# A change to a kernel

A Trainium2 kernel in raw Bass. Each change is traced through the code before it is run; then its result is given, and at the end why.

## The inputs

From the reference program:

~~~python
D_MODEL = 1024
BATCH = 1
SEQ = 512
DEPTH = 2
H_A = 8
NOPE = 64
ROPE_D = 32
V_A = 64
Q_LORA = 256
KV_LORA = 128
W_A = H_A * V_A
H_B = 8
HD_B = 64
W_B = H_B * HD_B
H_C = 8
HD_C = 64
W_C = H_C * HD_C
DECAY_LORA = 64
AAA_LORA = 64
MV_LORA = 32
SHIFT_COLS = 3 * W_C + DECAY_LORA + AAA_LORA
ROPE_THETA = 10000.0
Q_BLOCK = 128
RWKV_DECAY_SCALE = 0.606531
GN_EPS = 64e-5
EPS = 1e-6
NEG_INF = -1e30
IN_SIZES = (Q_LORA, KV_LORA, ROPE_D, W_A,
            W_B, W_B, W_B, H_B, W_B,
            SHIFT_COLS, W_C,
            3 * D_MODEL)
IN_COLS = sum(IN_SIZES)
RWKV_SIZES = (W_C, W_C, W_C, DECAY_LORA, AAA_LORA)
A_WIDTH = 512
A_CONV = 3
B_WIDTH = 512
B_CONV = 31
C_HEADS = 8
C_HEAD_DIM = 64
IDX_HEADS = 8
IDX_DIM = 32
TOPK_MAX = 256
DIFF_HEADS = 4
DIFF_HEAD_DIM = 64
NUM_BUCKETS = 32
MAX_DISTANCE = 128
N_ATTN_HEADS = C_HEADS + DIFF_HEADS
N_GROUPS = 4
EXPERTS_PER_GROUP = 8
N_EXPERTS = N_GROUPS * EXPERTS_PER_GROUP
TOP_E = 2
D_EXPERT = 512
MOE_BLOCK = 128
def setup_inputs(seed=0):
    out = dict(first_inputs(seed))
    for name, value in second_inputs(seed + 1).items():
        if name != "x":
            out[name + "_2"] = value
    return out
def setup_inputs(seed=0):
    import zlib
    import numpy as np
    out = dict(_drawn_inputs(seed))
    spreads = {}
    factors = {'mla_qa_g': 8.0,
     'mla_kva_g': 8.0,
     'mla_q_g': 8.0,
     'mla_knope_g': 8.0,
     'mla_krope_g': 8.0,
     'fox_q_g': 8.0,
     'fox_k_g': 8.0,
     'rwkv_k_k': 3.587,
     'rwkv_lnx_g': 4.075,
     'rwkv_lnx_b': 4.476,
     'ab_conv_b_bias_2': 8.0,
     'ab_ln_g_2': 14.773,
     'ab_ln_b_2': 64.0,
     'diff_lam_2': 2.983,
     'diff_norm_g_2': 15.286,
     'moe_br_g_2': 64.0,
     'moe_br_e_2': 64.0,
     'rel_bias_2': 3.773,
     'norm_g_2': 2.727,
     'ada_b_2': 3.682}
    for name, (base, spread) in spreads.items():
        noise = np.random.default_rng([zlib.crc32(name.encode()), seed]).standard_normal(out[name].shape)
        drawn = base * np.exp(spread * noise) if base else spread * noise
        out[name] = jnp.asarray(drawn.astype(out[name].dtype))
    for name, factor in factors.items():
        out[name] = (out[name] * factor).astype(out[name].dtype)
    return out
~~~

## The kernel

This version passes the check below. Parts that the changes do not touch are left out, as marked.

~~~python
from contextlib import ExitStack, nullcontext, contextmanager
import numpy as np
import concourse.bass as bass
from concourse import mybir
F32 = mybir.dt.float32
I32 = mybir.dt.int32
ALU = mybir.AluOpType
ACT = mybir.ActivationFunctionType
AX = mybir.AxisListType
P = 128
SEQ = 512
TILES = SEQ // P
D = 1024
DC = D // P
DEPTH = 2
BANK = 512
# ... lines 17 to 21 left out
WC = W // P
# ... lines 23 to 28 left out
CH = 64
NCH = SEQ // CH
SUB = 16
COL = {}
# ... lines 33 to 35 left out
    COL[_name] = _at
# ... lines 37 to 40 left out
        self.sem, self.base, self.total = sem, 0, 0
    def at(self, n):
        return self.sem, self.base + n
    def inc(self, n=1, times=1):
        self.total += n * times
        return self.sem, n
class Chip:
    def __init__(self, nc, ctx):
        self.nc, self.ctx = nc, ctx
        self.free, self.made = [], 0
        self.dirty, self.cleared = [], []
        self.bank = [ctx.enter_context(nc.psum_tensor(f"bank{i}", [P, BANK], F32)) for i in range(8)]
    def name_tables(self, t):
        self.ident, self.causal_add, self.ones, self.head_ones = t["ident"], t["causal_add"], t["ones"], t["head_ones"]
        self.chunk_masks = t["chunk_masks"].rearrange("p (n t) -> p n t", n=4)
        self.sub_lower, self.sub_upper, self.off_sub = t["sub_lower"], t["sub_upper"], t["off_sub"]
        self.before, self.block_starts, self.numbers, self.number = t["before"], t["block_starts"], t["numbers"], t["number"]
# ... lines 58 to 60 left out
    def sb(self, name, shape, dt=F32):
        return self.ctx.enter_context(self.nc.sbuf_tensor(name, shape, dt))
    def new_count(self):
        self.made += 1
        return Count(self.ctx.enter_context(self.nc.semaphore(f"count{self.made}")))
# ... lines 66 to 68 left out
            def _(sp):
                for c in self.dirty:
                    sp.sem_clear(c.sem)
        self.cleared, self.dirty = self.dirty + self.cleared, []
# ... lines 73 to 76 left out
        st = Stage(self, name)
# ... lines 78 to 85 left out
class Stage:
    serial = 0
    def __init__(self, chip, name):
        self.chip, self.name, self.counts = chip, name, []
        Stage.serial += 1
        self.id = Stage.serial
    def sb(self, name, shape, dt=F32):
        return self.ctx.enter_context(self.chip.nc.sbuf_tensor(f"{name}_{self.id}", shape, dt))
    def count(self, name, fresh=False):
# ... lines 95 to 104 left out
    def chain(self, eng, name):
        c, n = self.count(name), [0]
        def link(ins):
            n[0] += 1
            ins.then_inc(*c.inc())
            eng.wait_ge(*c.at(n[0]))
        return link
def gemm(chip, name, loads, jobs, slots=3, stage=None):
# ... lines 113 to 129 left out
        def _(sp):
            for i, load in enumerate(loads):
                if i >= n_slots:
                    sp.wait_ge(*summed.at(last_job[i - n_slots] + 1))
                for n, (dst, src) in enumerate(pieces[i]):
                    sp.dma_start(dst, src).then_inc(*loaded[i % n_slots][n].inc(16))
# ... lines 136 to 155 left out
        def _(act):
            evacuate(act, "act")
        @st.block.vector
        def _(dve):
            evacuate(dve, "dve")
# ... lines 161 to 164 left out
    def fm(self, act_fm, dram, c0, chunks, evac_of, eng="act", after=None):
# ... lines 166 to 184 left out
def over(ap, shape, axis):
    return ap.unsqueeze(axis).to_broadcast(shape)
class Roots:
# ... lines 188 to 194 left out
    def __call__(self, dve, link, ap, ins):
        self.n += 1
        ins.then_inc(*self.asked.inc())
        dve.wait_ge(*self.rooted.at(self.n))
        link(dve.reciprocal(ap, ap))
def group_rms(dve, link, root, out, x, sq, r, n, gain=None):
    shape = list(x.shape)
# ... lines 202 to 209 left out
    shape = [P, TILES, heads, h]
# ... lines 211 to 214 left out
        ins = dve.tensor_tensor(t[i], a, b, ALU.mult)
# ... lines 216 to 218 left out
def norm_to_fm(chip, x, fm, finish, rows=None, normed_tm=None):
    with chip.stage("norm") as st:
# ... lines 221 to 223 left out
        turned, moved = st.count("chunk_transposed"), st.count("chunk_moved")
        root = Roots(st)
        @st.block.scalar
        def _(act):
# ... lines 228 to 230 left out
            for c in range(DC):
                act.wait_ge(*turned.at(c + 1))
                finish(act, fm[:, c, :], chip.bank[c % 4][:, :], c).then_inc(*moved.inc())
        @st.block.vector
        def _(dve):
# ... lines 236 to 238 left out
            for t in range(TILES):
                if rows is None:
                    dve.tensor_scalar(xn[:, t, :], x[:, t, :], ss[:, t:t + 1], None, ALU.mult).then_inc(*normed.inc())
                else:
                    link(dve.scalar_tensor_tensor(xn[:, t, :], x[:, t, :], ss[:, t:t + 1], rows[0], ALU.mult, ALU.mult))
                    dve.tensor_tensor(xn[:, t, :], xn[:, t, :], rows[1], ALU.add).then_inc(*normed.inc())
        @st.block.tensor
        def _(pe):
            pe.wait_ge(*normed.at(TILES))
            for c in range(DC):
# ... lines 249 to 252 left out
                last.then_inc(*turned.inc())
def cols_of(dram, c0, n):
    kc = dram.shape[0] // P
    def load(slot):
        dst = slot[:, 0:kc * n].rearrange("p (k n) -> p k n", k=kc)
        src = dram[:, c0:c0 + n].rearrange("(k p) n -> p k n", p=P)
# ... lines 259 to 276 left out
def copy_to(dst):
    def fn(eng, psum):
        if eng.engine == mybir.EngineType.DVE:
            return eng.tensor_copy(dst, psum)
# ... lines 281 to 287 stand in the diff
        kT = [st.sb(f"kT{i}", [dk, SEQ]) for i in range(2)]
        prob = [st.sb(f"prob{i}", [P, SEQ]) for i in range(4)]
        pT = [st.sb(f"pT{i}", [P, TILES, SEQ]) for i in range(2)]
        nmax, sums = st.sb("nmax", [P, steps]), st.sb("sums", [P, steps])
        if bias is not None:
# ... lines 293 to 295 left out
        turned, qmoved, kmoved = st.count("qk_transposed"), st.count("q_moved"), st.count("k_moved")
# ... lines 297 to 306 left out
        B = chip.bank
        width = [(i + 1) * P if causal else SEQ for i in range(TILES)]
        if bias is not None:
            @st.block.sync
            def _(sp):
                for h in range(heads):
                    if h >= 2:
# ... lines 314 to 319 stand in the diff
                for n, (w, _) in enumerate(side_jobs):
                    if n >= 2:
                        sp.wait_ge(*side_summed.at(n - 1))
                    sp.dma_start(side_w[n % 2][:, :, :], w.rearrange("(k p) n -> p k n", p=P)).then_inc(*side_loaded[n % 2].inc(16))
        @st.block.tensor
        def _(pe):
# ... lines 326 to 334 left out
            def transpose_qk(h):
# ... lines 336 to 341 left out
                last.then_inc(*turned.inc())
# ... lines 343 to 381 left out
        def _(act):
            def move_q(h):
                act.wait_ge(*turned.at(h + 1))
                if h >= 2:
                    act.wait_ge(*scored.at(TILES * (h - 1)))
                act.activation(qT[h % 2][:, :], B[0][0:dk, :], ACT.Copy).then_inc(*qmoved.inc())
            move_q(0)
            for s in range(steps + 2):
# ... lines 390 to 399 left out
                if 0 < s <= steps and s % every == 0 and s // every <= n_side:
                    n = s // every - 1
                    act.wait_ge(*side_summed.at(n + 1))
                    act.activation(side_jobs[n][1], B[7][:, :], ACT.Copy).then_inc(*side_moved.inc())
                if s >= 2:
# ... lines 405 to 409 left out
                    act.activation(pT[h % 2][:, 0:n // P, i * P:(i + 1) * P],
                                   B[4 + s % 2][:, 0:n].rearrange("p (j q) -> p j q", q=P), ACT.Copy).then_inc(*pmoved.inc())
# ... lines 412 to 463 left out
def gate_jobs(fm, w_in, c0, sg):
    return [(w_in[:, c0 + c * P:c0 + (c + 1) * P], sg[:, c, :]) for c in range(DC)]
def merge(chip, sg, o_fm, w_p, merged, first, gate=None):
    work = Work()
    after = None
    if gate is not None:
        h, w_in, c0 = gate
        after = work.fm(h, w_in, c0, DC, lambda c: lambda act, ps: act.activation(sg[:, c, :], ps, ACT.Sigmoid))
    dst = merged if first else sg
# ... lines 473 to 477 left out
            def _(dve):
                dve.tensor_tensor(merged[:, :, :], merged[:, :, :], sg[:, :, :], ALU.add)
def silu_gate(work, fm, dram, c0, gate):
    work.fm(fm, dram, c0, WC, lambda c: lambda act, ps: act.activation(gate[:, c, :], ps, ACT.Silu))
def mla(chip, l, io, par, row, fm, o_fm, sg):
    with ExitStack() as ctx:
        def sb(name, shape):
            return ctx.enter_context(chip.nc.sbuf_tensor(f"mla_{name}_{l}", shape, F32))
        w_in = io["w_in"][l]
# ... lines 487 to 515 left out
                def _(pe):
                    pe.wait_ge(*normed.at(1))
                    for c in range(3):
                        for t in range(TILES):
                            last = pe.transpose(chip.bank[c][:, t * P:(t + 1) * P], low[:, t, c * P:(c + 1) * P], chip.ident)
                        last.then_inc(*turned.inc())
# ... lines 522 to 536 left out
                def pairs_of(t, c):
                    def pairs(w):
                        return [(ckvT[:, 0, t * P:(t + 1) * P], w[:, c * BANK:(c + 1) * BANK])]
                    return pairs
# ... lines 541 to 550 left out
                def _(act):
                    root.serve(act, ss[:, :], QK_A ** -0.5)
                    root.serve(act, ss[:, :])
# ... lines 554 to 564 left out
        attention(chip, "mla_attention", q, k, lambda h, j: v[:, j, h, :], QK_A, head_rows(o_fm), head_rows(gate),
                  side=(fm, gate_jobs(fm, w_in, COL["ga"], sg)))
def fox(chip, l, io, par, row, fm, o_fm, sg):
    DK = HD + 2
    with ExitStack() as ctx:
        def sb(name, shape):
            return ctx.enter_context(chip.nc.sbuf_tensor(f"fox_{name}_{l}", shape, F32))
        w_in = io["w_in"][l]
# ... lines 573 to 577 left out
        with ExitStack() as inner:
            def sbi(name, shape):
                return inner.enter_context(chip.nc.sbuf_tensor(f"fox_{name}_{l}", shape, F32))
# ... lines 581 to 592 left out
            with chip.stage("fox_heads") as st:
                absed, exped, logged = st.count("abs_ready"), st.count("exp_ready"), st.count("log_ready")
                summed, turned = st.count("cumsum_ready"), st.count("cumsum_transposed")
# ... lines 596 to 605 left out
                def _(dve):
# ... lines 607 to 618 left out
                    dve.wait_ge(*turned.at(1))
# ... lines 620 to 625 left out
                def _(pe):
                    pe.wait_ge(*summed.at(1))
                    for t in range(TILES):
                        last = pe.transpose(chip.bank[0][:, t * HEADS:(t + 1) * HEADS], ff[:, 1, t * P:(t + 1) * P],
# ... lines 630 to 636 stand in the diff
    with ExitStack() as ctx:
        def sb(name, shape):
            return ctx.enter_context(nc.sbuf_tensor(f"rwkv_{name}_{l}", shape, F32))
# ... lines 640 to 644 left out
        with ExitStack() as inner:
            def sbi(name, shape):
                return inner.enter_context(nc.sbuf_tensor(f"rwkv_{name}_{l}", shape, F32))
# ... lines 648 to 654 left out
            with chip.stage("rwkv_in") as st:
# ... lines 656 to 679 left out
                def _(act):
                    for n in range(2):
                        act.activation(lead[:, n, 0:1], chip.ident[:, 0:1], ACT.Copy, scale=0.0)
                    for c in range(n_chunks):
# ... lines 684 to 686 left out
                        act.activation(lead[:, c % 2, 1:SEQ + 1], chip.bank[c % 4][:, :], ACT.Copy).then_inc(*moved.inc())
                @st.block.vector
                def _(dve):
                    link = st.chain(dve, "shift_step")
                    diff = st.sb("diff", [P, SEQ])
                    for c in range(n_chunks):
                        dst = r[:, c, :] if c < 4 else k[:, c - 4, :] if c < 8 else vT[:, c - 8, :] if c < 12 else lora
# ... lines 694 to 696 left out
                        ins = dve.scalar_tensor_tensor(dst, diff[:, :], par("mu", c), x[:, 1:SEQ + 1], ALU.mult, ALU.add)
                        ins.then_inc(*freed.inc())
# ... lines 699 to 703 left out
                    def _(dve):
                        dve.tensor_copy(v_first[:, :, :], vT[:, :, :])
# ... lines 706 to 711 left out
                    def _(sp):
                        sp.dma_start(vdown[:, :, :], io["rwkv_v_down"][l - 1].rearrange("(k p) n -> p k n", p=P)
                                     ).then_inc(*vloaded.inc(16))
                        sp.dma_start(vup[:, :], io["rwkv_v_up"][l - 1]).then_inc(*vloaded.inc(16))
# ... lines 716 to 837 left out
            def _(pe):
                pe.wait_ge(*normed.at(1))
                for c in range(WC):
                    for t in range(TILES):
                        last = pe.transpose(chip.bank[c][:, t * P:(t + 1) * P], y[:, t, c * P:(c + 1) * P], chip.ident)
                    last.then_inc(*turned.inc())
            @st.block.scalar
            def _(act):
                root.serve(act, ms[:, 1, :])
                for c in range(WC):
                    act.wait_ge(*turned.at(c + 1))
                    act.activation(ln[:, c, :], chip.bank[c][:, :], ACT.Identity, scale=par("lnx_g", c),
                                   bias=par("lnx_b", c)).then_inc(*scaled.inc())
def rwkv_core(chip, l, left, right, vT, p_end, y):
    nc = chip.nc
    with ExitStack() as ctx:
        def sb(name, shape):
            return ctx.enter_context(nc.sbuf_tensor(f"core_{name}_{l}", shape, F32))
# ... lines 856 to 858 left out
        M, Q, E, X = ([sb(f"{n}{s}", [P, 4, P]) for s in range(2)] for n in ("M", "Q", "E", "X"))
# ... lines 860 to 1027 left out
            def _(pe):
                for n, (products, _) in enumerate(rounds):
                    if n >= 2:
                        pe.wait_ge(*moved.at(n - 1))
                    products(pe, chip.bank[4 * (n % 2):4 * (n % 2) + 4]).then_inc(*done.inc())
            @st.block.vector
            def _(dve):
                link = st.chain(dve, "chunk_step")
                for n, (_, move) in enumerate(rounds):
                    dve.wait_ge(*done.at(n + 1))
                    move(dve, link, chip.bank[4 * (n % 2):4 * (n % 2) + 4]).then_inc(*moved.inc())
# ... lines 1039 to 1045 left out
GROUPS, PER_GROUP = 4, 8
EXPERTS = GROUPS * PER_GROUP
D_EXP = 512
FC = D_EXP // P
SLOTS = 64
ITEMS = 2 * SEQ // SLOTS + EXPERTS + 4
# ... lines 1052 to 1071 left out
            def _(act):
                c = par("c")
                act.activation(cond[:, :, :], over(c, [P, DC, P], 2), ACT.Silu)
# ... lines 1075 to 1096 left out
            def _(dve):
                for n in range(2):
                    s = mod[:, 3 * n + 1, :]
                    dve.scalar_tensor_tensor(s, s, 1.0, gains[:, n, :], ALU.add, ALU.mult)
# ... lines 1101 to 1115 left out
            def _(dve):
                dve.tensor_tensor(x[:, :, :], x[:, :, :], y[:, :, :], ALU.add)
def conv_mixers(chip, io, par, fm, x, gate_row):
    w_in = io["ab_w_in"][0]
    with ExitStack() as ctx:
        def sb(name, shape):
            return ctx.enter_context(chip.nc.sbuf_tensor(f"conv_{name}", shape, F32))
# ... lines 1123 to 1197 left out
        table, before = st.sb("table", [P, 4 * BIAS_HEADS]), st.sb("before", [P, 4 * BIAS_HEADS])
# ... lines 1199 to 1201 left out
        cleared, loaded, ready = st.count("cleared"), st.count("loaded"), st.count("table_ready")
# ... lines 1203 to 1205 left out
        def _(pool):
            pool.memset(table[:, :], 0.0)
            pool.memset(before[:, :], 0.0).then_inc(*cleared.inc())
# ... lines 1209 to 1251 left out
def attn_mixers(chip, io, par, fm, x, gate_row, scratch):
    w_in = io["cd_w_in"][0]
    lambda_init = 0.8 - 0.6 * float(np.exp(-0.3))
    with ExitStack() as ctx:
        def sb(name, shape, dt=F32):
            return ctx.enter_context(chip.nc.sbuf_tensor(f"attn_{name}", shape, dt))
# ... lines 1258 to 1270 left out
        with ExitStack() as outer:
            q, k, v = (outer.enter_context(chip.nc.sbuf_tensor(f"topk_{n}", [P, TILES, HEADS, HD], F32)) for n in "qkv")
            with ExitStack() as inner:
# ... lines 1274 to 1298 left out
                    def _(pe):
                        pe.wait_ge(*loaded.at(64))
                        product(pe, chip.bank[0][:, :], [(wk[:, k, :, :].rearrange("p r n -> p (r n)"), fm[:, k, :]) for k in range(DC)]
                                ).then_inc(*summed.inc())
                    @st.block.scalar
                    def _(act):
                        act.wait_ge(*summed.at(1))
                        act.activation(kiT[:, :], chip.bank[0][:, :], ACT.Copy)
# ... lines 1307 to 1313 left out
                with chip.stage("top_keys") as st:
# ... lines 1315 to 1327 left out
                    def _(act):
                        for n in range(TILES * IDX_HEADS):
                            act.wait_ge(*summed.at(n + 1))
                            if n >= 2:
                                act.wait_ge(*added.at(n - 1))
                            act.activation(rel[n % 2][:, :], chip.bank[n % 4][:, :], ACT.Relu).then_inc(*rectified.inc())
                    @st.block.tensor
                    def _(pe):
                        pe.wait_ge(*rectified.at(TILES * IDX_HEADS))
                    heads_in(("q_c", "k_c", "v_c"), (q, k, v), eng="act", stage=st)
                    @st.block.vector
                    def _(dve):
                        link = st.chain(dve, "top_step")
                        for n in range(TILES * IDX_HEADS):
# ... lines 1342 to 1344 left out
                            dve.scalar_tensor_tensor(masks[:, t, :], rel[n % 2][:, :], wi[:, t, h:h + 1], base, ALU.mult, ALU.add
                                                     ).then_inc(*added.inc())
                            dve.wait_ge(*added.at(n + 1))
# ... lines 1348 to 1356 left out
        with ExitStack() as inner:
            def sbi(name, shape):
                return inner.enter_context(chip.nc.sbuf_tensor(f"diff_{name}", shape, F32))
# ... lines 1360 to 1365 left out
            with chip.stage("diff_out") as st:
# ... lines 1367 to 1372 left out
                def _(sp):
                    sp.dma_start(lam[:, :, :].rearrange("p a d -> p (a d)"), io["diff_lam"].to_broadcast([P, 4 * HD])
                                 ).then_inc(*loaded.inc(16))
                @st.block.scalar
                def _(act):
                    act.wait_ge(*dotted.at(1))
                    act.activation(ex[:, 0:2], ex[:, 0:2], ACT.Exp).then_inc(*exped.inc())
                    for h in range(DIFF_HEADS):
                        root.serve(act, rr[:, h, :], 1.0 - lambda_init)
                @st.block.tensor
                def _(pe):
                    pe.wait_ge(*squared.at(1))
                    for h in range(DIFF_HEADS):
                        pe.matmul(chip.bank[h][:, :], chip.ones, sq[:, h, :], start=True, stop=True).then_inc(*summed.inc())
                @st.block.vector
                def _(dve):
# ... lines 1389 to 1391 left out
                    dve.tensor_reduce(ex[:, 0:2], pr[:, :, :], AX.X, ALU.add).then_inc(*dotted.inc())
# ... lines 1393 to 1399 left out
                    for h in range(DIFF_HEADS):
                        dve.wait_ge(*summed.at(h + 1))
                        root(dve, link, rr[:, h, :], dve.tensor_scalar(rr[:, h, :], chip.bank[h][:, :], 1.0 / DIFF_V, EPS,
                                                                       ALU.mult, ALU.add))
# ... lines 1404 to 1410 stand in the diff
        gemm(chip, "router", [cols_of(io["router_w"][i], 0, n_r)],
             [j[:3] + ("dve",) + j[4:] for j in tm_jobs(0, fm, DC, n_r, 0, n_r, lambda t: copy_to(lg[:, t, :]))])
        with chip.stage("route") as st:
            rb, m = st.sb("rb", [P, n_r]), st.sb("m", [P, 8, TILES])
            a4, g4, t4 = (st.sb(n, [P, TILES, GROUPS]) for n in ("a4", "g4", "t4"))
# ... lines 1416 to 1421 stand in the diff
            @st.block.scalar
            def _(act):
                act.wait_ge(*shifted.at(1))
                act.activation(a4[:, :, :], a4[:, :, :], ACT.Exp).then_inc(*exped.inc())
                act.wait_ge(*shifted.at(2))
                act.activation(m[:, 3, :], m[:, 3, :], ACT.Exp).then_inc(*exped.inc())
            @st.block.vector
            def _(dve):
# ... lines 1430 to 1441 left out
                dve.tensor_tensor(a4[:, :, :], lgg, over(m[:, 0, :], [P, TILES, GROUPS], 2), ALU.subtract).then_inc(*shifted.inc())
# ... lines 1443 to 1446 left out
                for t in range(TILES):
                    link(dve.tensor_tensor(fine[:, t], lg[:, t, GROUPS:n_r].rearrange("p (g e) -> p g e", g=GROUPS),
                                           over(g4[:, t, :], shape[:1] + shape[2:], 2), ALU.mult))
                    link(dve.tensor_reduce(sel[:, t, :], fine[:, t].rearrange("p g e -> p e g"), AX.X, ALU.add))
                first_best(o1[:, :, :], sel[:, :, :], m[:, 2, :], t8[:, :, :], PER_GROUP)
                link(dve.scalar_tensor_tensor(sel[:, :, :], o1[:, :, :], TAKEN, sel[:, :, :], ALU.mult, ALU.add))
                first_best(o2[:, :, :], sel[:, :, :], m[:, 3, :], t8[:, :, :], PER_GROUP)
                dve.tensor_tensor(m[:, 3, :], m[:, 3, :], m[:, 2, :], ALU.subtract).then_inc(*shifted.inc())
# ... lines 1455 to 1479 stand in the diff
        ranked, placed, turned, taken = st.count("ranked"), st.count("placed"), st.count("turned"), st.count("hot_ready")
        tabled = st.count("tables_done")
        B = chip.bank
        @st.block.tensor
        def _(pe):
            for t in range(TILES):
                product(pe, B[0][:, t * E:(t + 1) * E], [(chip.before, routed[:, t, :])] +
                        [(chip.ones, routed[:, u, :]) for u in range(t)])
            product(pe, B[0][:, TILES * E:(TILES + 1) * E], [(chip.ones, routed[:, u, :]) for u in range(TILES)]
                    ).then_inc(*ranked.inc())
# ... lines 1490 to 1502 stand in the diff
            link = st.chain(dve, "plan_step")
            dve.wait_ge(*ranked.at(1))
            total = B[0][:, TILES * E:(TILES + 1) * E]
            link(dve.tensor_tensor(t3[:, :, :], over(total, [P, E, SEQ // SLOTS], 2),
                                   over(chip.block_starts, [P, E, SEQ // SLOTS], 1), ALU.is_gt))
            link(dve.tensor_reduce(blocks[:, :], t3[:, :, :], AX.X, ALU.add))
# ... lines 1509 to 1513 left out
            dve.tensor_tensor(slot[:, :, :], slot[:, :, :], over(blocks[:, :], [P, TILES, E], 1), ALU.add).then_inc(*placed.inc())
            link(dve.tensor_scalar(half[:, :], chip.numbers[0:1, 0:ITEMS], 2.0, None, ALU.mult))
            link(dve.tensor_scalar(half[:, :], half[:, :], last[0:1, E - 1:E], None, ALU.is_lt))
            link(dve.tensor_reduce(row[:, 0:1], half[:, :], AX.X, ALU.add))
            dve.wait_ge(*turned.at(1))
# ... lines 1519 to 1525 stand in the diff
            dve.wait_ge(*tabled.at(1))
# ... lines 1527 to 1543 stand in the diff
            return st.count(name, fresh=True)
        gate_loaded, up_loaded, down_loaded = one("gate_loaded"), one("up_loaded"), one("down_loaded")
# ... lines 1546 to 1566 stand in the diff
                    sp.dma_start(wg[s][:, :, :], expert_of("moe_w_gate", e[s])).then_inc(*gate_loaded.inc(16))
                sp.wait_ge(*up_done.at(p + 1))
                for s in range(2):
                    sp.dma_start(wu[s][:, :, :], expert_of("moe_w_up", e[s])).then_inc(*up_loaded.inc(16))
# ... lines 1571 to 1576 stand in the diff
                pe.sem_inc(c.sem, 1)
            def gather(q):
                pe.wait_ge(*picked.at(q + 1))
                pe.wait_ge(*filled.at(q + 1))
                for k in range(DC):
                    ins = product(pe, B[6 + k // 4][:, (k % 4) * P:(k % 4 + 1) * P],
                                  [(h[:, t, k * P:(k + 1) * P], pick[:, t, :, :].rearrange("p a s -> p (a s)")) for t in range(TILES)])
                ins.then_inc(*gathered.inc())
            def side_by_side(bank, chunks, lhs, weights, cols):
                for k in range(chunks):
                    for s in range(2):
# ... lines 1588 to 1631 stand in the diff
                for n in range(2):
                    ins = act.activation(hs[:, 4 * n:4 * n + 4, :], B[6 + n][:, :].rearrange("p (k n) -> p k n", k=4), ACT.Copy)
                ins.then_inc(*filled.inc())
            fill(0)
# ... lines 1636 to 1704 stand in the diff
        def sb(name, shape):
            return ctx.enter_context(nc.sbuf_tensor(name, shape, F32))
        mod = sb("mod", [P, 6, D])
        params = sb("params2", [P, N_P2])
        scratch = nc.dram_tensor("bias_scratch", [4 * BIAS_HEADS, TILES, P // 4, SEQ], F32, kind="Internal").ap()
# ... lines 1710 to 1715 left out
            def _(sp):
                sp.dma_start(params[:, :], io["params_2"]).then_inc(*loaded.inc(16))
                sp.wait_ge(*loaded.at(16))
        for i in range(DEPTH):
            modulation(chip, i, io, par, mod)
            with nc.sbuf_tensor(f"mixer_fm_{i}", [P, DC, SEQ], F32) as fm:
# ... lines 1722 to 1728 left out
        with chip.stage("final_norm") as st:
# ... lines 1730 to 1733 left out
            def _(sp):
                sp.dma_start(g[:, :], io["norm_rows"][2 * DEPTH:2 * DEPTH + 1, :].to_broadcast([P, D])).then_inc(*loaded.inc(16))
            @st.block.scalar
            def _(act):
                for t in range(TILES):
                    act.activation(sq[:, t, :], x[:, t, :], ACT.Square, accum_out=ss[:, t:t + 1]).then_inc(*squared.inc())
                root.serve(act, ss[:, :])
# ... lines 1741 to 1748 left out
def first_block(chip, io, x, params, rows):
    nc = chip.nc
    with ExitStack() as ctx:
        def sb(name, shape):
            return ctx.enter_context(nc.sbuf_tensor(name, shape, F32))
        fm = sb("fm", [P, DC, SEQ])
# ... lines 1755 to 1757 left out
        for l in range(DEPTH):
# ... lines 1759 to 1767 left out
            with nc.sbuf_tensor(f"merge_gate_{l}", [P, DC, SEQ], F32) as sg:
# ... lines 1769 to 1776 left out
            for c in range(2):
                loads.append(cols_of(io["w_out"][l], c * BANK, BANK))
                def add(t, c=c):
                    dst = x[:, t, c * BANK:(c + 1) * BANK]
# ... lines 1781 to 1791 left out
ROW_AT, N_ROW = {}, 0
# ... lines 1793 to 1820 left out
             ("before", row < col), ("block_starts", np.tile(SLOTS * np.arange(SEQ // SLOTS)[None, :], (P, 1))),
             ("numbers", np.tile(np.arange(max(SLOTS, ITEMS))[None, :], (P, 1))), ("number", i[:, None]),
             ("chunk_keep", keep), ("cos", tok(np.cos(ang))), ("sin", tok(np.sin(ang)))]
    at, where = 0, {}
# ... lines 1825 to 1828 left out
def program(nc, io, out):
    with ExitStack() as ctx:
        chip = Chip(nc, ctx)
# ... lines 1832 to 1835 left out
        rows = chip.sb("rows", [P, N_ROW])
        chip.name_tables({name: consts[:, at:at + n] for name, (at, n) in where.items()})
        with chip.stage("start") as st:
            loaded = st.count("inputs_loaded")
            @st.block.sync
            def _(sp):
                sp.dma_start(x[:, :, :], io["x"].rearrange("o (t p) d -> p (o t) d", p=P)).then_inc(*loaded.inc(16))
                sp.dma_start(consts[:, :], io["shape_consts"]).then_inc(*loaded.inc(16))
# ... lines 1844 to 1849 stand in the diff
            stored = st.count("output_stored")
            @st.block.sync
            def _(sp):
                sp.dma_start(out.rearrange("o (t p) d -> p (o t) d", p=P), x[:, :, :]).then_inc(*stored.inc(16))
                sp.wait_ge(*stored.at(16))
# ... lines 1855 to 1857 left out
def laid_out(inputs):
# ... lines 1859 to 1863 left out
    cols, rows = [], []
# ... lines 1865 to 1898 left out
    io = {k[3:]: nc.dram_tensor(k, v.shape, mybir.dt.from_np(v.dtype), kind="ExternalInput").ap() for k, v in arrays.items()}
# ... lines 1900 to 1903 left out
~~~

## The check

Each version is built for the chip and then run in the instruction-level simulator with its race detector on. The run must end, and the outputs must be finite and agree with the reference within bounds. A version can fail by a data race, a semaphore race, a deadlock, NaN or inf, wrong values, a read of memory that it has not written, or a refusal by the build. The simulator fills memory that was never written with NaN and refuses most reads of bytes that still belong to an earlier tile.

## Change 1, to the kernel above

~~~diff
--- before.py
+++ after.py
@@ -281,7 +281,7 @@
         return eng.activation(dst, psum, ACT.Copy)
     return fn
 def attention(chip, name, q, k, v, dk, out_fm, gate, dv=HD, heads=HEADS, causal=True, scale=1.0, bias=None, masks=None,
-              side=None):
+              side=None, cleared_rows=None):
     steps = heads * TILES
     with chip.stage(name) as st:
         qT = [st.sb(f"qT{i}", [dk, SEQ]) for i in range(2)]
@@ -314,6 +314,15 @@
                         sp.wait_ge(*maxed.at(TILES * (h - 1)))
                     for dst, src in bias(h):
                         sp.dma_start(dst(bias_sb[h % 2]), src).then_inc(*loaded[h % 2].inc(16))
+        if cleared_rows is not None:
+            zero, zeroed, wiped = st.sb("zero", [P, D]), st.count("zero_ready"), chip.new_count()
+            @st.block.gpsimd
+            def _(pool):
+                pool.memset(zero[:, :], 0.0).then_inc(*zeroed.inc())
+                pool.wait_ge(*zeroed.at(1))
+                for n in range(cleared_rows.shape[0] // P):
+                    pool.dma_start(cleared_rows[n * P:(n + 1) * P, :], zero[:, :]).then_inc(*wiped.inc(16))
+                pool.wait_ge(*wiped.at(wiped.total))
         if side:
             @st.block.sync
             def _(sp):
@@ -630,7 +639,7 @@
                                             chip.ident[0:HEADS, 0:HEADS])
                     last.then_inc(*turned.inc())
         attention(chip, "fox_attention", q, k, lambda h, j: v[:, j, h, :], DK, head_rows(o_fm), head_rows(gate),
-                  side=(fm, gate_jobs(fm, w_in, COL["gb"], sg)))
+                  side=(fm, gate_jobs(fm, w_in, COL["gb"], sg)), cleared_rows=chip.expert_rows if l == 0 else None)
 def rwkv(chip, l, io, par, fm, o_fm, v_first):
     nc = chip.nc
     w_in = io["w_in"][l]
@@ -1404,7 +1413,7 @@
                         link(dve.scalar_tensor_tensor(y_fm[:, WC + h, :], maps[:, 2 * h, :], par("diff_norm_g"), rr[:, h, :],
                                                       ALU.mult, ALU.mult))
         add_gated(chip, "attn_out", x, y_fm, io["cd_w_out"][0], gate_row)
-def route(chip, i, io, fm, gates, routed):
+def route(chip, i, io, fm, choice, weight, routed):
     n_r = GROUPS + EXPERTS
     with ExitStack() as ctx:
         lg = ctx.enter_context(chip.nc.sbuf_tensor(f"logits_{i}", [P, TILES, n_r], F32))
@@ -1416,6 +1425,7 @@
             fine, sel = st.sb("fine", [P, TILES, GROUPS, PER_GROUP]), st.sb("sel", [P, TILES, PER_GROUP])
             o1, o2, t8 = (st.sb(n, [P, TILES, PER_GROUP]) for n in ("o1", "o2", "t8"))
             loaded, shifted, exped = st.count("loaded"), st.count("shifted"), st.count("exped")
+            chosen = st.count("choice_placed")
             @st.block.sync
             def _(sp):
                 sp.dma_start(rb[:, :], io["router_b"][i:i + 1, :].to_broadcast([P, n_r])).then_inc(*loaded.inc(16))
@@ -1455,25 +1465,23 @@
                 dve.wait_ge(*exped.at(2))
                 link(dve.tensor_scalar(m[:, 4, :], m[:, 3, :], 1.0, None, ALU.add))
                 link(dve.reciprocal(m[:, 4, :], m[:, 4, :]))
-                link(dve.tensor_tensor(m[:, 4, :], m[:, 4, :], m[:, 1, :], ALU.mult))
-                link(dve.tensor_tensor(m[:, 5, :], m[:, 4, :], m[:, 3, :], ALU.mult))
-                e8 = [P, TILES, PER_GROUP]
-                link(dve.tensor_tensor(t8[:, :, :], o1[:, :, :], o2[:, :, :], ALU.add))
-                link(dve.tensor_tensor(o1[:, :, :], o1[:, :, :], over(m[:, 4, :], e8, 2), ALU.mult))
-                link(dve.tensor_tensor(o2[:, :, :], o2[:, :, :], over(m[:, 5, :], e8, 2), ALU.mult))
-                link(dve.tensor_tensor(o1[:, :, :], o1[:, :, :], o2[:, :, :], ALU.add))
-                for dst, src in ((gates, o1), (routed, t8)):
-                    dv = dst[:, :, :].rearrange("p t (g e) -> p t g e", g=GROUPS)
+                link(dve.tensor_tensor(weight[:, 0, :], m[:, 4, :], m[:, 1, :], ALU.mult))
+                link(dve.tensor_tensor(weight[:, 1, :], weight[:, 0, :], m[:, 3, :], ALU.mult))
+                for n, src in enumerate((o1, o2)):
+                    dv = choice[:, n].rearrange("p t (g e) -> p t g e", g=GROUPS)
                     for t in range(TILES):
-                        link(dve.tensor_tensor(dv[:, t], over(g4[:, t, :], shape[:1] + shape[2:], 2),
-                                               over(src[:, t, :], shape[:1] + shape[2:], 1), ALU.mult))
-def plan(chip, i, gates, routed, slot_of, gate_of, counts):
+                        dve.tensor_tensor(dv[:, t], over(g4[:, t, :], shape[:1] + shape[2:], 2),
+                                          over(src[:, t, :], shape[:1] + shape[2:], 1), ALU.mult).then_inc(*chosen.inc())
+                dve.wait_ge(*chosen.at(2 * TILES))
+                dve.tensor_tensor(routed[:, :, :], choice[:, 0], choice[:, 1], ALU.add)
+def plan(chip, i, choice, routed, slot_of, row_of, counts):
     E = EXPERTS
     with chip.stage("plan") as st:
         slot, t3 = st.sb("slot", [P, TILES, E]), st.sb("t3", [P, E, TILES * 2])
         blocks, first = st.sb("blocks", [P, E]), st.sb("first", [P, E])
         last = st.sb("last", [P, E])
-        slotT, gateT = st.sb("slotT", [E, SEQ]), st.sb("gateT", [E, SEQ])
+        slotT = st.sb("slotT", [E, SEQ])
+        mine, rowf = st.sb("mine", [P, 2 * TILES, E]), st.sb("rowf", [P, 2 * TILES])
         rangeT, hot = st.sb("rangeT", [E, 2]), st.sb("hot", [E, ITEMS])
         row = st.sb("row", [1, 1 + ITEMS])
         half = st.sb("half", [1, ITEMS])
@@ -1490,13 +1498,11 @@
             pe.wait_ge(*placed.at(1))
             for t in range(TILES):
                 pe.transpose(B[1][0:E, t * P:(t + 1) * P], slot[:, t, :], chip.ident)
-                pe.transpose(B[2][0:E, t * P:(t + 1) * P], gates[:, t, :], chip.ident)
             pe.transpose(B[3][0:E, 0:P], first[:, :], chip.ident)
             pe.transpose(B[3][0:E, P:2 * P], last[:, :], chip.ident).then_inc(*turned.inc())
             pe.wait_ge(*taken.at(1))
             for t in range(TILES):
                 pe.matmul(B[4][:, t * ITEMS:(t + 1) * ITEMS], slotT[:, t * P:(t + 1) * P], hot[:, :], start=True, stop=True)
-                pe.matmul(B[5][:, t * ITEMS:(t + 1) * ITEMS], gateT[:, t * P:(t + 1) * P], hot[:, :], start=True, stop=True)
             pe.matmul(B[6][0:1, 0:ITEMS], chip.number[0:E, :], hot[:, :], start=True, stop=True).then_inc(*tabled.inc())
         @st.block.vector
         def _(dve):
@@ -1519,7 +1525,6 @@
             link(dve.tensor_copy(rangeT[:, 0:1], B[3][0:E, 0:1]))
             link(dve.tensor_copy(rangeT[:, 1:2], B[3][0:E, P:P + 1]))
             link(dve.tensor_copy(slotT[:, :], B[1][0:E, :]))
-            link(dve.tensor_copy(gateT[:, :], B[2][0:E, :]))
             link(dve.tensor_scalar(hot[:, :], chip.numbers[0:E, 0:ITEMS], rangeT[:, 0:1], None, ALU.is_ge))
             dve.scalar_tensor_tensor(hot[:, :], chip.numbers[0:E, 0:ITEMS], rangeT[:, 1:2], hot[:, :], ALU.is_lt, ALU.mult
                                      ).then_inc(*taken.inc())
@@ -1527,17 +1532,19 @@
             shape = [P, TILES, ITEMS]
             link(dve.scalar_tensor_tensor(slot_of[:, :, :], over(chip.numbers[:, 0:ITEMS], shape, 1), -float(SLOTS),
                                           B[4][:, 0:TILES * ITEMS].rearrange("p (t j) -> p t j", t=TILES), ALU.mult, ALU.add))
-            link(dve.tensor_copy(gate_of[:, :, :], B[5][:, 0:TILES * ITEMS].rearrange("p (t j) -> p t j", t=TILES)))
+            for n in range(2):
+                link(dve.tensor_tensor(mine[:, n * TILES:(n + 1) * TILES, :], choice[:, n], slot[:, :, :], ALU.mult))
+            link(dve.tensor_reduce(rowf[:, :], mine[:, :, :], AX.X, ALU.add))
+            link(dve.tensor_copy(row_of[:, :], rowf[:, :]))
             link(dve.tensor_copy(row[:, 1:1 + ITEMS], B[6][0:1, 0:ITEMS]))
             link(dve.tensor_copy(counts[:, :], row[:, :]))
-def item_experts(chip, i, io, h, slot_of, gate_of, counts, acc):
+def item_experts(chip, i, io, h, slot_of, counts, gate_row, made):
     B = chip.bank
-    n_spread = TILES * 2
     with chip.stage("items") as st:
         wg, wu = ([st.sb(f"{n}{s}", [P, DC, D_EXP]) for s in range(2)] for n in ("wg", "wu"))
         wd = [st.sb(f"wd{s}", [P, FC, D]) for s in range(2)]
-        pick, spread = st.sb("pick", [P, TILES, 2, SLOTS]), st.sb("spread", [P, TILES, 2, SLOTS])
-        spreadT, y = st.sb("spreadT", [P, SEQ]), st.sb("y", [P, D])
+        pick = st.sb("pick", [P, TILES, 2, SLOTS])
+        y = st.sb("y", [P, D])
         hs = st.sb("hs", [P, DC, P])
         hid, hidT = st.sb("hid", [P, D_EXP]), st.sb("hidT", [P, FC, P])
         def one(name):
@@ -1546,21 +1553,17 @@
         gate_done, up_done, down_done = one("gate_done"), one("up_done"), one("down_done")
         silued, hidden, hturned, hmoved = one("silu"), one("hidden"), one("hidden_turned"), one("hidden_moved")
         picked, gathered, filled = one("picked"), one("gathered"), one("slots_filled")
-        weighed, turned, tmoved = one("spread_ready"), one("spread_turned"), one("spread_moved")
-        yready, spreaded, added, cleared = one("y_ready"), one("spread_product"), one("added"), one("cleared")
+        yready, yfree, yread = one("y_ready"), one("y_free"), one("y_read")
+        ystored = chip.new_count()
         def pairs_of(eng):
             return eng.value_load(counts[0:1, 0:1], min_val=1, max_val=ITEMS // 2 - 1)
-        @st.block.gpsimd
-        def _(pool):
-            pool.memset(spreadT[:, :], 0.0)
-            pool.memset(y[:, :], 0.0)
-            pool.memset(acc[:, :, :], 0.0).then_inc(*cleared.inc())
         @st.block.sync
         def _(sp):
             def expert_of(name, e):
                 w = io[name].rearrange("l e a n -> (l e) a n")
                 return w[bass.ds(e + i * EXPERTS, 1), :, :].rearrange("o (k p) n -> p (o k) n", p=P)
-            with sp.Fori(0, pairs_of(sp)) as p:
+            n = pairs_of(sp)
+            with sp.Fori(0, n) as p:
                 e = [sp.value_load(counts[0:1, bass.ds(p * 2 + s + 1, 1)], min_val=0, max_val=EXPERTS - 1) for s in range(2)]
                 sp.wait_ge(*gate_done.at(p + 1))
                 for s in range(2):
@@ -1571,6 +1574,14 @@
                 sp.wait_ge(*down_done.at(p + 1))
                 for s in range(2):
                     sp.dma_start(wd[s][:, :, :], expert_of("moe_w_down", e[s])).then_inc(*down_loaded.inc(16))
+        @st.block.gpsimd
+        def _(pool):
+            pool.sem_inc(yfree.sem, 1)
+            with pool.Fori(0, pairs_of(pool)) as p:
+                pool.wait_ge(*yready.at(p + 1))
+                pool.dma_start(made[bass.ds(p * P, P), :], y[:, :]).then_inc(*ystored.inc(16))
+                pool.wait_ge(*ystored.at(16 * p + 16))
+                pool.sem_inc(yfree.sem, 1)
         @st.block.tensor
         def _(pe):
             for c in (gate_done, up_done, down_done):
@@ -1588,44 +1599,27 @@
                         rows = slice(s * SLOTS, (s + 1) * SLOTS)
                         ins = pe.matmul(bank[rows, :], lhs[:, k, rows], weights[s][:, k, cols], start=(k == 0), stop=(k == chunks - 1))
                 return ins
-            def spread_back(p):
-                pe.wait_ge(*tmoved.at(p + 1))
-                pe.wait_ge(*yready.at(p + 1))
-                for n in range(n_spread):
-                    t, d = divmod(n, 2)
-                    pe.wait_ge(*added.at(n_spread * p + n + 1))
-                    pe.matmul(B[4 + n % 2][:, :], spreadT[:, t * P:(t + 1) * P], y[:, d * BANK:(d + 1) * BANK],
-                              start=True, stop=True).then_inc(*spreaded.inc())
-            pe.wait_ge(*cleared.at(1))
             gather(0)
             n = pairs_of(pe)
             with pe.Fori(0, n) as p:
                 pe.wait_ge(*filled.at(p + 2))
-                pe.wait_ge(*yready.at(p + 1))
                 pe.wait_ge(*gate_loaded.at(32 * p + 32))
                 side_by_side(B[0], DC, hs, wg, slice(0, D_EXP)).then_inc(*gate_done.inc())
                 pe.wait_ge(*up_loaded.at(32 * p + 32))
                 side_by_side(B[1], DC, hs, wu, slice(0, D_EXP)).then_inc(*up_done.inc())
-                spread_back(p)
+                gather(p + 1)
                 pe.wait_ge(*hidden.at(p + 1))
                 for f in range(FC):
                     ins = pe.transpose(B[2][:, f * P:(f + 1) * P], hid[:, f * P:(f + 1) * P], chip.ident)
                 ins.then_inc(*hturned.inc())
-                pe.wait_ge(*weighed.at(p + 1))
-                for t in range(TILES):
-                    ins = pe.transpose(B[3][:, t * P:(t + 1) * P], spread[:, t, :, :].rearrange("p a s -> p (a s)"), chip.ident)
-                ins.then_inc(*turned.inc())
                 pe.wait_ge(*hmoved.at(p + 1))
                 pe.wait_ge(*down_loaded.at(32 * p + 32))
+                pe.wait_ge(*yread.at(p + 1))
                 for d in range(2):
-                    ins = side_by_side(B[d], FC, hidT, wd, slice(d * BANK, (d + 1) * BANK))
+                    ins = side_by_side(B[4 + d], FC, hidT, wd, slice(d * BANK, (d + 1) * BANK))
                 ins.then_inc(*down_done.inc())
-                gather(p + 1)
-            spread_back(n)
         @st.block.scalar
         def _(act):
-            act.wait_ge(*cleared.at(1))
-            act.sem_inc(yready.sem, 1)
             act.sem_inc(filled.sem, 1)
             def fill(q):
                 act.wait_ge(*gathered.at(q + 1))
@@ -1636,69 +1630,75 @@
             with act.Fori(0, pairs_of(act)) as p:
                 act.wait_ge(*gate_done.at(p + 2))
                 act.activation(hid[:, :], B[0][:, :], ACT.Silu).then_inc(*silued.inc())
+                act.wait_ge(*up_done.at(p + 2))
+                fill(p + 1)
                 act.wait_ge(*hturned.at(p + 1))
                 act.activation(hidT[:, :, :], B[2][:, :].rearrange("p (f n) -> p f n", f=FC), ACT.Copy).then_inc(*hmoved.inc())
-                act.wait_ge(*down_done.at(p + 2))
-                for n in range(2):
-                    ins = act.activation(y[:, n * BANK:(n + 1) * BANK], B[n][:, :], ACT.Copy)
-                ins.then_inc(*yready.inc())
-                fill(p + 1)
         @st.block.vector
         def _(dve):
-            dve.sem_inc(added.sem, 2)
-            dve.wait_ge(*cleared.at(1))
-            dve.sem_inc(tmoved.sem, 1)
+            dve.sem_inc(yread.sem, 1)
             slots = over(chip.numbers[:, 0:SLOTS], [P, TILES, SLOTS], 1)
             def make_pick(q):
                 for a in range(2):
                     ins = dve.tensor_tensor(pick[:, :, a, :], slots,
                                             slot_of[:, :, bass.ds(q * 2 + a, 1)].to_broadcast([P, TILES, SLOTS]), ALU.is_equal)
                 ins.then_inc(*picked.inc())
-            def add_spread(p):
-                for n in range(n_spread):
-                    t, d = divmod(n, 2)
-                    dve.wait_ge(*spreaded.at(n_spread * p + n + 1))
-                    dst = acc[:, t, d * BANK:(d + 1) * BANK]
-                    dve.tensor_tensor(dst, dst, B[4 + n % 2][:, :], ALU.add).then_inc(*added.inc())
             make_pick(0)
             n = pairs_of(dve)
             with dve.Fori(0, n) as p:
-                dve.wait_ge(*picked.at(p + 1))
-                for a in range(2):
-                    ins = dve.tensor_tensor(spread[:, :, a, :], pick[:, :, a, :],
-                                            gate_of[:, :, bass.ds(p * 2 + a, 1)].to_broadcast([P, TILES, SLOTS]), ALU.mult)
-                ins.then_inc(*weighed.inc())
                 dve.wait_ge(*gathered.at(p + 1))
-                dve.wait_ge(*weighed.at(p + 1))
                 make_pick(p + 1)
                 dve.wait_ge(*silued.at(p + 1))
                 dve.wait_ge(*up_done.at(p + 2))
                 dve.tensor_tensor(hid[:, :], B[1][:, :], hid[:, :], ALU.mult).then_inc(*hidden.inc())
-                add_spread(p)
-                dve.wait_ge(*turned.at(p + 1))
-                dve.tensor_copy(spreadT[:, :], B[3][:, :]).then_inc(*tmoved.inc())
-            add_spread(n)
+                dve.wait_ge(*down_done.at(p + 2))
+                dve.wait_ge(*yfree.at(p + 1))
+                for d in range(2):
+                    cols = slice(d * BANK, (d + 1) * BANK)
+                    ins = dve.tensor_tensor(y[:, cols], B[4 + d][:, :], gate_row[:, cols], ALU.mult)
+                ins.then_inc(*yready.inc())
+                dve.wait_ge(*yready.at(p + 1))
+                dve.sem_inc(yread.sem, 1)
 def experts(chip, i, io, x, norm_rows, gate_row):
     with ExitStack() as ctx:
         def sb(name, shape, dt=F32):
             return ctx.enter_context(chip.nc.sbuf_tensor(f"experts_{name}_{i}", shape, dt))
-        acc, h = sb("acc", [P, TILES, D]), sb("h", [P, TILES, D])
-        slot_of, gate_of = sb("slot_of", [P, TILES, ITEMS]), sb("gate_of", [P, TILES, ITEMS])
-        counts = sb("counts", [1, 1 + ITEMS], I32)
-        with ExitStack() as inner:
-            gates, routed = (inner.enter_context(chip.nc.sbuf_tensor(f"{n}_{i}", [P, TILES, EXPERTS], F32)) for n in ("gates", "routed"))
-            fm = inner.enter_context(chip.nc.sbuf_tensor(f"experts_fm_{i}", [P, DC, SEQ], F32))
-            norm_to_fm(chip, x, fm, plain, norm_rows, h)
-            route(chip, i, io, fm, gates, routed)
-            plan(chip, i, gates, routed, slot_of, gate_of, counts)
-        item_experts(chip, i, io, h, slot_of, gate_of, counts, acc)
+        made = chip.expert_rows
+        weight, row_of = sb("weight", [P, 2, TILES]), sb("row_of", [P, 2 * TILES], I32)
+        with ExitStack() as items:
+            h = items.enter_context(chip.nc.sbuf_tensor(f"experts_h_{i}", [P, TILES, D], F32))
+            slot_of = items.enter_context(chip.nc.sbuf_tensor(f"experts_slot_of_{i}", [P, TILES, ITEMS], F32))
+            counts = items.enter_context(chip.nc.sbuf_tensor(f"experts_counts_{i}", [1, 1 + ITEMS], I32))
+            with ExitStack() as inner:
+                choice = inner.enter_context(chip.nc.sbuf_tensor(f"choice_{i}", [P, 2, TILES, EXPERTS], F32))
+                routed = inner.enter_context(chip.nc.sbuf_tensor(f"routed_{i}", [P, TILES, EXPERTS], F32))
+                fm = inner.enter_context(chip.nc.sbuf_tensor(f"experts_fm_{i}", [P, DC, SEQ], F32))
+                norm_to_fm(chip, x, fm, plain, norm_rows, h)
+                route(chip, i, io, fm, choice, weight, routed)
+                plan(chip, i, choice, routed, slot_of, row_of, counts)
+            item_experts(chip, i, io, h, slot_of, counts, gate_row, made)
         chip.clear_fresh()
         with chip.stage("moe_residual") as st:
+            rows = st.sb("rows", [P, 2 * TILES, D])
+            fetched = chip.rows_fetched
+            once = [st.count(f"tile{t}_once") for t in range(TILES)]
+            order = [(t, n) for t in range(TILES) for n in range(2)]
+            @st.block.gpsimd
+            def _(pool):
+                for t, n in order:
+                    at = n * TILES + t
+                    pool.indirect_dma_start(out=rows[:, at, :], out_offset=None, in_=made,
+                                            in_offset=bass.IndirectOffsetOnAxis(ap=row_of[:, at:at + 1], axis=0)
+                                            ).then_inc(*fetched[at].inc(16))
             @st.block.vector
             def _(dve):
-                link = st.chain(dve, "residual_step")
-                link(dve.tensor_tensor(acc[:, :, :], acc[:, :, :], over(gate_row, [P, TILES, D], 1), ALU.mult))
-                dve.tensor_tensor(x[:, :, :], x[:, :, :], acc[:, :, :], ALU.add)
+                for t, n in order:
+                    at = n * TILES + t
+                    dve.wait_ge(*fetched[at].at(16 * (i + 1)))
+                    if n:
+                        dve.wait_ge(*once[t].at(1))
+                    dve.scalar_tensor_tensor(x[:, t, :], rows[:, at, :], weight[:, n, t:t + 1], x[:, t, :], ALU.mult, ALU.add
+                                             ).then_inc(*once[t].inc())
 def second_block(chip, io, x):
     nc = chip.nc
     with ExitStack() as ctx:
@@ -1844,6 +1844,8 @@
                 sp.dma_start(params[:, :], io["params"]).then_inc(*loaded.inc(16))
                 sp.dma_start(rows[:, :], io["rows"].to_broadcast([P, N_ROW])).then_inc(*loaded.inc(16))
                 sp.wait_ge(*loaded.at(64))
+        chip.rows_fetched = [chip.new_count() for _ in range(2 * TILES)]
+        chip.expert_rows = nc.dram_tensor("expert_rows", [ITEMS * SLOTS, D], F32, kind="Internal").ap()
         first_block(chip, io, x, params, rows)
         second_block(chip, io, x)
         with chip.stage("end") as st:
~~~

### Trace

1. Hunks in order.
   - `attention` gains `cleared_rows`. It adds `zero` [P, D] (4 KiB per partition), `zeroed`, `wiped` and a gpsimd block that writes DRAM. `fox` passes `chip.expert_rows` when l == 0.
   - `route` gives `choice` [P,2,TILES,E], `weight` [P,2,TILES] and `routed`, with the count `chosen`.
   - `plan` drops the gate transposes and matmuls (banks 2 and 5) and adds `mine`, `rowf` and `row_of` (int32).
   - `item_experts` drops the spread path. Its down product goes to banks 4 and 5, DVE writes `y`, and pool stores it to `made`; new are `yfree`, `yread`, `ystored`.
   - `experts` fetches rows by indirect DMA and accumulates into `x`.
   - `program` makes eight `rows_fetched` counts and the DRAM tensor [ITEMS*SLOTS, D].

2. Clearing. ITEMS = 2*512/64 + 32 + 4 = 52, so there are 3328 rows, 26 blocks of 128. The memset increments `zeroed`, and pool waits on it before the first DMA. The 26 DMAs share `wiped`, so intermediate values prove nothing, as the Trainium skill's DMA page warns. The only wait is for `wiped.total` = 416, the full sum, so it is sound. GpSimd issuing DMAs from SBUF is legal. The 4 KiB is added in one attention stage; the total cannot be formed because many allocations are left out.

3. `route`. Does any read precede its write on DVE? `m[:, 4, :]` is linked, `weight[:, 0, :]` is linked, then `weight[:, 1, :]` reads it times `m[:, 3, :]`. These are the old products in new memory. `choice[:, n]` for n = 0, 1 and t = 0..3 is eight writes to disjoint slices, each incrementing `chosen`. `dve.wait_ge(*chosen.at(2 * TILES))` is 8, then `routed` is summed. All 32 columns of each `dv[:, t]` are covered by the 4x8 product, so `choice` is wholly written. The broadcast shapes [P, 4, 8] are those of the deleted lines. The final add carries no increment and is read by PE in the next stage; the stage's closing lines are left out, and nothing printed shows it open.

4. `plan`. Is `slot` visible when `mine` reads it? Its last write increments `placed` without a link. DVE later waits `tabled.at(1)`; PE raises that only after `pe.wait_ge(*placed.at(1))`. The chain closes it. `mine[:, 0:4]` is choice 0 times slot and `mine[:, 4:8]` choice 1 times slot. The reduce over 32 experts leaves one selected value per token, and the copy casts an exact small integer to int32. Non-selected entries meet a zero factor.

5. Is `slot` a global row number? `slot_of` is the slot minus 64 times the item index, compared with 0..63. A token picked for item j at place s therefore has slot 64*j + s. Lines 1509 to 1513, which build `slot`, are left out, but this use fixes the meaning for a selected expert. Pair p holds items 2p and 2p+1 on partitions 0..63 and 64..127, stored at `made[bass.ds(p * P, P), :]`, so row 64*j + s agrees. The largest count is 25, so p = 24 ends at row 3200 of 3328. `make_pick(25)` reads columns 50 and 51 of 52.

6. `item_experts`, start. `filled` gets 1 from act, `yfree` 1 from pool, `yread` 1 from DVE, and the three done counts 1 each from PE. `yready` now starts at 0, and pool waits `yready.at(p + 1)`, 1 at p = 0: consistent. PE's `gather(0)` needs picked 1 and filled 1; both arrive. Act's `fill(0)` takes filled to 2.

7. Trip p = 0. PE needs filled 2, then gate (gate_done 2) and up (up_done 2). `gather(1)` waits picked 2 and filled 2. DVE's `make_pick(1)` needs gathered 1, which `gather(0)` gave. Act does silu at gate_done 2, waits up_done 2, then `fill(1)` at gathered 2. DVE makes `hidden` 1, PE transposes, and act copies `hidT`. PE's down waits yread 1, the initial value. DVE waits down_done 2 and yfree 1, writes `y`, waits yready 1 and raises yread to 2. Pool stores at yready 1, waits ystored 16 and raises yfree to 2. No cycle appears.

8. Trip p = 7. Down waits yread 8, raised after the `y` products of trip 6 completed, so banks 4 and 5 are free. DVE waits yfree 8, raised after ystored reached 112, so the store of trip 6 has landed before `y` is overwritten. Only one store is in flight on `ystored`, so no other DMA can supply the count.

9. Removed waits: what now guards `hidT`? Act formerly waited `down_done.at(p + 2)` before looping. Now it overwrites `hidT` in trip p+1 after `hturned.at(p + 2)`. Those transposes follow the down matmuls of trip p on PE, and the Trainium skill's TensorE page says matmuls complete in program order. So `hturned` implies the reads are finished.

10. `hs` is refilled after up_done p+2, when both readers of trip p are finished; the next gate waits filled p+3. Banks 6 and 7 are rewritten only after `filled.at(q + 1)`. Banks 0 and 1 are rewritten by the next trip after PE has waited `hidden`, which follows act's read of bank 0 and DVE's of bank 1. Bank 2 is guarded by `hmoved`, and `hid` by act's `hturned` wait. `pick` is overwritten after `gathered`, and its other reader, `spread`, is gone.

11. The last trip. `gather(n)` and `fill(n)` match `make_pick(n)` made in trip n-1. Pool, DVE, PE and act all loop the same `counts[0:1, 0:1]`. Pool's last wait is on the store itself, so `made` is complete before the stage ends.

12. Operands. `tensor_tensor(y[:, cols], B[4 + d][:, :], gate_row[:, cols], ...)` has one PSUM input and one SBUF input on VectorE, both [128, 512] fp32: legal. Only the second of the two increments `yready`; the queue is FIFO on VectorE, and act's `fill` uses the same form. Pool touches only SBUF and DRAM.

13. `moe_residual`. Index `at = n * TILES + t` matches `rowf`. Each fetch has its own semaphore, so no two in-flight DMAs share one. At i = 0 the wait is 16 and at i = 1 it is 32; these counts come from `chip.new_count` and are not stage counts. Could a clear reset them? `clear_fresh` visits `self.dirty`, filled in lines left out; nothing printed puts them there. `once[t]` orders the second accumulation of each tile behind the first. The sum is weight times (expert times gate row), added to x: the old algebra.

14. Memory reuse between layers. All fetches of i = 0 are waited on by DVE before it adds, so the stores of i = 1 cannot meet them across the stages. Every fetched row was stored in that layer. The residual's `rows` is 8*4 KiB = 32 KiB, with `h` and `slot_of` already released; `acc` is gone from the crowded items stage.

15. Weighing. The riskiest new access is the overwrite of `y` under a store in flight, closed by `dve.wait_ge(*yfree.at(p + 1))` after pool's `ystored` wait; next is `hidT`, closed by PE order. Residual risk is the unseen space in fox attention and the builder's treatment of pool DMAs. A pass is forecast.

Verdict before the run: it passes the check (chance of passing: 83 in 100).

### Result

The version passed the check. It also gave the right result on a Trainium2 chip.

## Why change 1 passed

A near version failed with a semaphore race:

~~~text
SemaphoreRace: Pool (I-18536) drains, which waits for semaphore $140 count41 to reach 560, the software DGE's count for the DMAs it queued on it, but the semaphore is at 272 after being decremented or cleared without a dma_reset: on hardware Pool is still waiting (dma_reset the semaphore before clearing it).
~~~

From that version to this one:

~~~diff
--- before.py
+++ after.py
@@ -1554,5 +1554,6 @@
         silued, hidden, hturned, hmoved = one("silu"), one("hidden"), one("hidden_turned"), one("hidden_moved")
         picked, gathered, filled = one("picked"), one("gathered"), one("slots_filled")
-        yready, ystored, yfree, yread = one("y_ready"), one("y_stored"), one("y_free"), one("y_read")
+        yready, yfree, yread = one("y_ready"), one("y_free"), one("y_read")
+        ystored = chip.new_count()
         def pairs_of(eng):
             return eng.value_load(counts[0:1, 0:1], min_val=1, max_val=ITEMS // 2 - 1)
~~~

The change could most easily have broken at the semaphore of Pool's stores of `y`. This version has `ystored = chip.new_count()`, made once per `item_experts` call. Pool's loop raises it by 16 a store and waits `ystored.at(16 * p + 16)`. That proves each store landed before `yfree` lets DVE overwrite `y`.

The near version made the same count with `one("y_stored")`, which returns `st.count(name, fresh=True)`. `experts` calls `chip.clear_fresh()` after each `item_experts`, and a printed `sp.sem_clear(c.sem)` loop runs over `self.dirty`. The lines that fill `dirty` and hand cleared counts out again are left out; the message says the semaphore was decremented or cleared, and the only such call printed is that `sem_clear`.

In that run Pool's drain waited for 560, the software DGE's own total, but the semaphore stood at 272. The difference is 288, that is 18 stores of 16; 272 is 17. Likely the first layer made 18 stores, the clear removed them, and the second made 17.

The rule comes from the message: a semaphore that GpSimd DMAs increment must not be decremented or cleared without a `dma_reset` when a later Pool drain waits for the software DGE's count on it. The DMA skill page says to dedicate one semaphore, which must be 0 at first DMA use. `wiped` and `rows_fetched` are also `chip.new_count()`. The chip run of this version was right; no chip run of the near version is shown.

The trace in hindsight. The forecast was right. Steps 8 and 11 settle the store's overlap with `y` correctly, but neither asks what clears `ystored`, the risk the near version shows. Step 13 asks that question only of the `rows_fetched` counts ("Could a clear reset them?") and rests on left-out lines that fill `self.dirty`; the passing run supports its answer. Steps 2, 3 and 5 also rest on left-out lines: the space in the attention stage, the closing of a stage, and how `slot` is built. The pass settles the doubts about space and Pool's DMAs named in step 15.

To carry over. When a change makes GpSimd issue DMAs, follow each semaphore they increment to every place that clears or reuses it, here `clear_fresh`, as well as checking its waits. The software DGE keeps its own running count, by the checker's message.
